# A change to a kernel

A Trainium2 kernel in Tile for eight cores. Each change is traced through the code before it is run; then its result is given, and at the end why.

## The inputs

From the reference program:

~~~python
D_MODEL = 1024
BATCH = 1
SEQ = 2048
DEPTH = 2
GRID_W = 64
CTX_LEN = 256
EPS = 1e-6
GDN_QK_HEADS = 8
GDN_V_HEADS = 16
GDN_HEAD_DIM = 128
GDN_QK_W = GDN_QK_HEADS * GDN_HEAD_DIM
GDN_V_W = GDN_V_HEADS * GDN_HEAD_DIM
GDN_QKV_W = 2 * GDN_QK_W + GDN_V_W
GDN_IN_W = GDN_QKV_W + GDN_V_W + 4 * GDN_V_HEADS
GDN_CHUNK = 64
LRU_W = D_MODEL
LRU_BLOCKS = 4
LRU_BS = LRU_W // LRU_BLOCKS
RG_C = 8.0
CONV_W = 4
CONV_LEFT = 2
N_GDN = (DEPTH + 1) // 2
N_LRU = DEPTH // 2
kernel_name = "hybrid_gdn_rglru_prefix_dit"
~~~

## The kernel

This version passes the check below. Parts that the changes do not touch are left out, as marked.

~~~python
import numpy as np
import ml_dtypes
import concourse.bass as bass
from concourse import mybir
BF = mybir.dt.bfloat16
F = mybir.dt.float32
ACT = mybir.ActivationFunctionType
OP = mybir.AluOpType
ALL = ("core_a", "core_b", "hbm")
RG = [list(range(8))]
EPS = 1e-6
NCH = 18
HALO = 259
OWN = 294
def input_shard_spec():
    return {"mod_w": (None, None, ALL), "mod_b": (None, ALL)}
NQB = 2
def _bwd_chunk(n):
    return 1 - n if n < 2 else 19 - n
def _rev(t, a, b):
    return t[:, b : (a - 1 if a else None) : -1]
def kernel(tc, ins, outs):
    nc = tc.nc
    PS = bass.MemoryType.PSUM
    bf = ml_dtypes.bfloat16
    out_dram = outs[0][0]
    pid = nc.sync.partition_id()
# ... lines 28 to 40 left out
    i16 = np.tile(np.eye(16).reshape(1, 256), (128, 1))
    cb = np.concatenate([eye, mneg.reshape(128, 512), off, ndiag, esel3, esel2, i16, off16], axis=1).astype(bf)
    cb_d = nc.inline_tensor(cb, name="cb")
    triF = (r[:, None] <= r[None, :]).astype(np.float32)
    triB = (r[:, None] >= r[None, :]).astype(np.float32)
    cf_d = nc.inline_tensor(np.concatenate([triF, triB], axis=1).astype(np.float32), name="cf")
# ... lines 47 to 52 left out
    own_d = nc.inline_tensor(own, name="own")
    from contextlib import ExitStack
    es = ExitStack()
    cp = es.enter_context(tc.tile_pool(name="const", bufs=1))
    psA = es.enter_context(tc.tile_pool(name="psA", bufs=5, space=PS))
    psS = es.enter_context(tc.tile_pool(name="psS", bufs=3, space=PS))
    def PA(dt=F, n=512):
        return psA.tile([128, n], dt, name="pa", tag="pa")
    def PG():
        return psA.tile([128, 4, 128], F, name="pg", tag="pa")
    def PSq():
        return psS.tile([128, 4, 128], F, name="pq", tag="pq")
    cbt = cp.tile([128, cb.shape[1]], BF, name="cbt")
    nc.scalar.dma_start(out=cbt[:], in_=cb_d[:])
    IDN = cbt[:, 0:128]
    MNEG = cbt[:, 128:640].rearrange("p (a b) -> p a b", a=4)
    OFF = cbt[:, 640:768]
    NDIAG = cbt[:, 768:896]
    E3 = cbt[:, 896:932]
    E2 = cbt[:, 932:968]
    cft = cp.tile([128, 256], F, name="cft")
    nc.scalar.dma_start(out=cft[:], in_=cf_d[:])
    TRIF, TRIB = cft[:, 0:128], cft[:, 128:256]
    I16 = cbt[:, 968:1224].rearrange("p (a b) -> p a b", a=16)
    OFF16 = cbt[:, 1224:1352]
    ones_f = cp.tile([128, 128], F, name="ones_f")
    nc.vector.memset(ones_f[:], 1.0)
    ones_b = cp.tile([128, 128], BF, name="ones_b")
    nc.vector.memset(ones_b[:], 1.0)
    epst = cp.tile([128, 1], F, name="epst")
    nc.vector.memset(epst[:], EPS)
    onec = cp.tile([128, 1], F, name="onec")
    nc.vector.memset(onec[:], 1.0)
    eps_on = cp.tile([128, 1], F, name="eps_on")
    nc.vector.memset(eps_on[:], 512.0 * EPS * 4.0 * EPS)
    powc = cp.tile([128, 18], F, name="powc")
    nc.gpsimd.memset(powc[:], -0.5)
    powh = cp.tile([128, 18], F, name="powh")
    nc.gpsimd.memset(powh[:], 0.5)
    P0 = cp.tile([128, 128], BF, name="P0")
    P1 = cp.tile([128, 128], BF, name="P1")
    P2 = cp.tile([128, 128], BF, name="P2")
    nc.vector.memset(P0[:], 0.0)
    nc.gpsimd.memset(P1[0:32, :], 0.0)
    nc.gpsimd.memset(P2[:], 0.0)
    def rows(src):
        return src.rearrange("a (b p) -> (a b) p", p=128)
    nc.scalar.dma_start(out=P0[0:8, :], in_=rows(ins["c"][:]))
    nc.scalar.dma_start(out=P0[8:16, :], in_=ins["c_ctx"][:].rearrange("(b p) -> b p", p=128))
    nc.scalar.dma_start(out=P0[16:22, :], in_=rows(ins["mod_b"][:]))
    nc.scalar.dma_start(out=P0[22:38, :], in_=rows(ins["norm_g"][:]))
    Pm = cp.tile([128, 256], F, name="Pm")
    Pc = cp.tile([128, 128], F, name="Pc")
    pt0 = PA(BF, 1024)
    nc.tensor.transpose(pt0[:, 0:128], P0[:], IDN)
    nc.vector.tensor_copy(Pc[:], pt0[:, 0:128])
    kk_p = es.enter_context(tc.tile_pool(name="kk", bufs=1))
    o_acc = kk_p.tile([128, NCH, 2, 128], BF, name="o_acc", tag="kA")
    zs = kk_p.tile([128, 2, NCH * 128], BF, name="zs", tag="kB")
    qT = kk_p.tile([128, NCH, 128], BF, name="qT", tag="kC")
    xT = kk_p.tile([128, 8, OWN], BF, name="xT")
    g4 = kk_p.tile([128, NCH, 4], F, name="g4")
    lw = es.enter_context(tc.tile_pool(name="lw", bufs=1))
    es1 = ExitStack()
    gp = es1.enter_context(tc.tile_pool(name="gdn", bufs=1))
    ktok = gp.tile([128, NCH, 128], BF, name="ktok")
    vtok = gp.tile([128, NCH, 2, 128], BF, name="vtok")
    kkf = gp.tile([128, NCH, 128], BF, name="kkf")
    kk16 = gp.tile([128, NCH, 128], BF, name="kk16")
    kko = gp.tile([128, NCH, 128], BF, name="kko")
    kqs = gp.tile([128, NCH, 128], BF, name="kqs")
    rk2 = gp.tile([128, NCH], F, name="rk2")
    irk = gp.tile([128, NCH], F, name="irk")
    qbd = []
    for i in range(NQB):
        t = gp.tile([128, 16, 2, 128], BF, name=f"qbd{i}")
        nc.gpsimd.memset(t[:], 0.0)
        qbd.append(t)
    Sst = [gp.tile([128, 4, 128], BF, name=f"S{i}") for i in range(2)]
    nc.vector.memset(Sst[0][:], 0.0)
    gcT3 = gp.tile([128, 2, 128], BF, name="gcT3")
    nsT3 = gp.tile([128, 2, 128], BF, name="nsT3")
    egT2 = gp.tile([128, 2, 128], BF, name="egT2")
    neg_eg = gp.tile([128, NCH, 4], F, name="neg_eg")
    kds = gp.tile([128, NCH, 4], F, name="kds")
    glx = gp.tile([128, NCH, 4], F, name="glx")
    es2 = ExitStack()
    wp = es2.enter_context(tc.tile_pool(name="win", bufs=1, side="right"))
    Wg = lw.tile([128, 8, 768], BF, name="Wg", tag="Wg")
    Wab = wp.tile([128, 8, 64], BF, name="Wab")
    Wsel = wp.tile([128, 8, 4, 2], BF, name="Wsel")
    win = ins["gdn_w_in"][0].rearrange("(k p) c -> p k c", p=128)
    hT = lw.tile([128, 8, NCH * 128], BF, name="hT", tag="big")
    diag0 = wp.tile([128, 4, 4, 128], BF, name="diag0")
    es3 = ExitStack()
    xp = es3.enter_context(tc.tile_pool(name="xp", bufs=3))
    xl = ins["x"][0].rearrange("(n p) d -> p n d", p=128)
    xts = {}
    def load_x(c0, nb):
        xt = xp.tile([128, 4, 1024], BF, name="xt", tag="xt")
        src = ins["ctx"][0].rearrange("(n p) d -> p n d", p=128) if c0 == 0 else xl[:, c0 - 2 : c0 - 2 + nb]
        nc.sync.dma_start(out=xt[:, 0:nb], in_=src)
        xts[c0] = xt
    modws = []
    for l in range(2):
        modw = xp.tile([128, 8, 384], BF, name=f"modw{l}", bufs=1)
        nc.sync.dma_start(out=modw[:], in_=ins["mod_w"][l].rearrange("(k p) c -> p k c", p=128))
        modws.append(modw)
    load_x(0, 2)
    load_x(2, 4)
    nc.sync.dma_start(out=Wg[:, :, 0:128], in_=win[:, :, bass.ds(pid * 128, 128)])
    nc.sync.dma_start(out=Wg[:, :, 128:256], in_=win[:, :, bass.ds(1024 + pid * 128, 128)])
    nc.sync.dma_start(out=Wg[:, :, 256:512], in_=win[:, :, bass.ds(2048 + pid * 256, 256)])
    gc_d = ins["gdn_conv"][0]
    gcv = gc_d[:, 0:2048].rearrange("j (s c) -> s j c", s=2)
    for sg in range(2):
        nc.sync.dma_start(out=P2[4 * sg : 4 * sg + 4, :], in_=gcv[sg][:, bass.ds(pid * 128, 128)])
    nc.sync.dma_start(out=P2[8:12, :], in_=gc_d[:, bass.ds(2048 + pid * 256, 128)])
    nc.sync.dma_start(out=P2[12:16, :], in_=gc_d[:, bass.ds(2176 + pid * 256, 128)])
    load_x(14, 4)
    nc.sync.dma_start(out=Wab[:], in_=win[:, :, 6144:6208])
    nc.sync.dma_start(out=P2[16:17, :], in_=ins["gdn_norm_g"][:])
    nc.sync.dma_start(out=P1[32:64, :], in_=rows(ins["lru_conv_w"][0]))
    nc.sync.dma_start(out=P1[64:72, :], in_=rows(ins["lru_conv_b"][:]))
    nc.sync.dma_start(out=P1[72:88, :], in_=rows(ins["lru_b_r"][0]))
    nc.sync.dma_start(out=P1[88:104, :], in_=rows(ins["lru_b_i"][0]))
    nc.sync.dma_start(out=P1[104:120, :], in_=rows(ins["lru_lambda"][0]))
    nc.sync.dma_start(out=P1[120:128, :], in_=ins["final_g"][:].rearrange("(b p) -> b p", p=128))
    owt = cp.tile([128, 34], F, name="owt")
    nc.sync.dma_start(out=owt[:], in_=own_d[bass.ds(pid, 1), :].broadcast_to([128, 34]))
    dtb = cp.tile([128, 4], BF, name="dtb")
    alg = cp.tile([128, 4], BF, name="alg")
    nc.sync.dma_start(out=dtb[:].rearrange("p (d h) -> p d h", d=2), in_=ins["gdn_dt_bias"][0][:, bass.ds(pid * 2, 2)].unsqueeze(0).broadcast_to([128, 2, 2]))
    nc.sync.dma_start(out=alg[:].rearrange("p (d h) -> p d h", d=2), in_=ins["gdn_a_log"][0][:, bass.ds(pid * 2, 2)].unsqueeze(0).broadcast_to([128, 2, 2]))
    nc.sync.dma_start(out=Wg[:, :, 512:768], in_=win[:, :, bass.ds(4096 + pid * 256, 256)])
    sct = cp.tile([128, 16], F, name="sct")
    nc.scalar.activation(sct[:], Pc[:, 0:16], ACT.Tanh, scale=0.5)
    sc2 = cp.tile([128, 16], F, name="sc2")
    nc.vector.scalar_tensor_tensor(sc2[:], sct[:], 1.0, Pc[:, 0:16], OP.add, OP.mult)
    scb = cp.tile([128, 8, 2], BF, name="scb")
    nc.vector.tensor_scalar(scb[:].rearrange("p k v -> p v k"), sc2[:].rearrange("p (v k) -> p v k", v=2), 0.5, None, OP.mult)
    pmod = PA()
    first = True
    for l in range(2):
        for t in range(3):
            o0 = t * 4 + l * 2
            for k in range(8):
                nc.tensor.matmul(pmod[:, o0 : o0 + 2], lhsT=modws[l][:, k, t * 128 : t * 128 + 128], rhs=scb[:, k, :], start=first, stop=(k == 7), skip_group_check=True)
                first = False
    mymod = cp.tile([128, 3, 2, 2], F, name="mymod")
    mb = Pc[:, 16:22].rearrange("p (l t) -> p t l", l=2).unsqueeze(3).broadcast_to([128, 3, 2, 2])
    nc.vector.tensor_tensor(mymod[:], pmod[:, 0:12].rearrange("p (t l v) -> p t l v", t=3, l=2), mb, OP.add)
    modall = cp.tile([128, 8, 12], F, name="modall")
    mymod_f = mymod[:].rearrange("p t l v -> p (t l v)")
    with tc.collective(replica_groups=RG, shared_outs=[modall[:]], sems=1) as cc:
        (recv,) = cc.sems
        inc = cc.remote_dma_broadcast_einops(modall[:], mymod_f, remote_sem=recv, repeat="R p f -> S p R f")
        cc.wait_inc(recv, inc, acquire=[modall[:]])
    MOD = modall[:].rearrange("p R (t q) -> p (R t) q", t=3)
    Gm = cp.tile([128, 8, 4], F, name="Gm")
    for l in range(2):
        ng = Pc[:, 22 + 8 * l : 30 + 8 * l].unsqueeze(2).broadcast_to([128, 8, 2])
        nc.vector.scalar_tensor_tensor(Gm[:, :, 2 * l : 2 * l + 2], MOD[:, 8:16, 2 * l : 2 * l + 2], 1.0, ng, OP.add, OP.mult)
    def SHIFT(l, v, m):
        return MOD[:, m, 2 * l + v : 2 * l + v + 1]
    def SCALE(l, v, m):
        return Gm[:, m, 2 * l + v : 2 * l + v + 1]
    def GATE(l, v, m):
        return MOD[:, 16 + m, 2 * l + v : 2 * l + v + 1]
    def param_T(i, P):
        pt = PA(BF, 1024)
        nc.tensor.transpose(pt[:, 0:128], P[:], IDN)
        nc.vector.tensor_copy(Pm[:, i * 128 : i * 128 + 128], pt[:, 0:128])
    param_T(1, P2)
    ngh = cp.tile([128, 1], F, name="ngh")
    nc.vector.tensor_scalar(ngh[:], Pm[:, 144:145], 0.5, None, OP.mult)
    for m in range(4):
        for j in range(4):
            c0 = 128 + m * 4 + j
            nc.gpsimd.tensor_scalar(diag0[:, m, j, :], IDN, Pm[:, c0 : c0 + 1], None, OP.mult)
    ssq = wp.tile([128, NCH], F, name="ssq")
    rst = wp.tile([128, NCH], F, name="rst")
    jp = es3.enter_context(tc.tile_pool(name="junk", bufs=1))
    rp = es2.enter_context(tc.tile_pool(name="raw", bufs=2, side="right"))
    def hblk(blk):
        c0, nb = blk[0], len(blk)
        v = 1 if c0 == 0 else 0
        if c0 not in xts:
            load_x(c0, nb)
        xt = xts[c0]
        for c in blk:
            if c % 2 == 0:
                jk = jp.tile([128, 1024], BF, name="jk")
                nc.scalar.activation(jk[:], xt[:, c - c0], ACT.Square, accum_out=ssq[:, c : c + 1])
            else:
                jk = jp.tile([128, 1024], BF, name="jk2")
                nc.vector.scalar_tensor_tensor(jk[:], xt[:, c - c0], 1.0, xt[:, c - c0], OP.mult, OP.mult, accum_out=ssq[:, c : c + 1])
        sl = slice(c0, c0 + nb)
        nc.vector.tensor_scalar(ssq[:, sl], ssq[:, sl], 1.0 / 1024, EPS, OP.mult, OP.add)
        nc.gpsimd.tensor_tensor(rst[:, sl], ssq[:, sl], powc[:, 0:nb], OP.pow)
        for c in blk:
            nc.vector.tensor_scalar(xt[:, c - c0], xt[:, c - c0], rst[:, c : c + 1], None, OP.mult)
        yield
        for k in range(8):
            if k % 2 == 0 and k:
                yield
            pt = PA(BF, 1024)
            for i, c in enumerate(blk):
                nc.tensor.transpose(pt[:, i * 128 : i * 128 + 128], xt[:, c - c0, k * 128 : k * 128 + 128], IDN)
            dst = hT[:, k, c0 * 128 : (c0 + nb) * 128]
            if k % 2 == 0:
                nc.vector.tensor_scalar(dst, pt[:, 0 : nb * 128], SCALE(0, v, k), SHIFT(0, v, k), OP.mult, OP.add)
            else:
                nc.scalar.activation(dst, pt[:, 0 : nb * 128], ACT.Identity, bias=SHIFT(0, v, k), scale=SCALE(0, v, k))
    def inproj(chunks, early=False):
        def PI(dt=F, n=512):
            if early:
                return psS.tile([128, n], dt, name="pi", tag="pq")
            return PA(dt, n)
        c0, nb = chunks[0], len(chunks)
# ... lines 273 to 276 left out
        raw = rp.tile([128, 4, 387], BF, name="raw")
# ... lines 278 to 288 left out
        vT = rp.tile([128, 2, 384], BF, name="vT")
        kT = rp.tile([128, 3, 128], BF, name="kT")
        for m in (1, 2, 3, 0):
# ... lines 292 to 294 left out
            th = rp.tile([128, 384], BF, name="th")
# ... lines 296 to 302 left out
            nc.vector.scalar_tensor_tensor(dst, th[:, 0:n], 1.0, ps[:, 0:n], OP.add, OP.mult)
            yield
        for i, c in enumerate(chunks):
            pt = PI(BF, 1024)
            nc.tensor.transpose(pt[:, 0:128], kT[:, i, :], IDN)
            nc.tensor.transpose(pt[:, 128:256], vT[:, 0, i * 128 : i * 128 + 128], IDN)
            nc.tensor.transpose(pt[:, 256:384], vT[:, 1, i * 128 : i * 128 + 128], IDN)
            jk = rp.tile([128, 128], BF, name="jks")
            sk = rp.tile([128, 1], F, name="sk")
            nc.scalar.activation(jk[:], pt[:, 0:128], ACT.Square, accum_out=sk[:])
            nc.vector.tensor_scalar(sk[:], sk[:], 4.0 * EPS, None, OP.add)
            nc.vector.reciprocal(rk2[:, c : c + 1], sk[:])
            nc.gpsimd.tensor_tensor(irk[:, c : c + 1], sk[:], powh[:, 0:1], OP.pow)
            nc.vector.tensor_copy(ktok[:, c, :], pt[:, 0:128])
            nc.vector.tensor_scalar(vtok[:, c].rearrange("p h d -> p (h d)"), pt[:, 128:384], irk[:, c : c + 1], None, OP.mult)
            pk = PI().rearrange("p (a b) -> p a b", a=4)
            nc.tensor.matmul(pk[:, 0, :], lhsT=kT[:, i, :], rhs=kT[:, i, :], start=True, stop=True, skip_group_check=True)
            nc.tensor.matmul(pk[:, 1, :], lhsT=kT[:, i, :], rhs=qT[:, c, :], start=False, stop=True, skip_group_check=True)
            nc.vector.scalar_tensor_tensor(kkf[:, c, :], pk[:, 0, :], rk2[:, c : c + 1], NDIAG, OP.mult, OP.mult)
            nc.scalar.activation(kqs[:, c, :], pk[:, 1, :], ACT.Copy, scale=rk2[:, c : c + 1])
            nc.vector.tensor_tensor(kko[:, c, :], kkf[:, c, :], OFF, OP.mult)
            nc.gpsimd.tensor_tensor(kk16[:, c, :], kkf[:, c, :], OFF16, OP.mult)
            yield
    tanhs = []
    def zproj(chunks):
        c0, n = chunks[0], len(chunks) * 128
        t0 = c0 * 128
        for m in range(2):
            ps = PA()
            for k in range(8):
                nc.tensor.matmul(ps[:, 0:n], lhsT=Wg[:, k, 512 + m * 128 : 640 + m * 128], rhs=hT[:, k, t0 : t0 + n], start=(k == 0), stop=(k == 7))
            th = rp.tile([128, 384], BF, name="th")
            tanhs.append(nc.scalar.activation(th[:, 0:n], ps[:, 0:n], ACT.Tanh, scale=0.5))
            nc.vector.scalar_tensor_tensor(zs[:, m, t0 : t0 + n], th[:, 0:n], 1.0, ps[:, 0:n], OP.add, OP.mult)
            nc.vector.tensor_scalar(zs[:, m, t0 : t0 + n], zs[:, m, t0 : t0 + n], ngh[:], None, OP.mult)
            yield
    Ds = {}
    GN = ((0, 2), (2, 4), (6, 4), (10, 4), (14, 4))
    scrs = {}
    xin_dma = {}
    def group_a(g, eng):
        n0, G = GN[g]
        D = dp.tile([128, 4, 4, 128], BF, name="D", bufs=3)
        Ds[g] = D
        for i in range(G):
            n = n0 + i
            u, jn = n // 9, (n % 9) * 4
            pd = PG()
            nc.tensor.matmul(pd[:], lhsT=IDN, rhs=MNEG, start=True, stop=False, skip_group_check=True)
            nc.tensor.matmul(pd[:], lhsT=nsT3[0:108, u, :], rhs=E3[0:108, jn : jn + 4].unsqueeze(2).broadcast_to([108, 4, 128]), start=False, stop=False, skip_group_check=True)
            for s in range(4):
                nc.tensor.matmul(pd[:, s, :], lhsT=E3[0:108, jn + s : jn + s + 1].broadcast_to([108, 128]), rhs=gcT3[0:108, u, :], start=False, stop=True, skip_group_check=True)
            nc.scalar.activation(D[:, i], pd[:], ACT.Exp)
            yield
        vdf = dp.tile([128, 4, G, 32], BF, name="vdf", tag="vdf")
        vdb = dp.tile([128, 2, G, 32], BF, name="vdb", tag="vdb")
        b0, b1 = sorted((_bwd_chunk(n0), _bwd_chunk(n0 + G - 1)))
        for i in range(4):
            q = slice(32 * i, 32 * i + 32)
            kf = kkf[q, n0 : n0 + G, q].unsqueeze(2).broadcast_to([32, G, 2, 32])
            kb = _rev(kkf[q], b0, b1)[:, :, q].unsqueeze(2).broadcast_to([32, G, 2, 32])
            nc.vector.tensor_tensor(vdf[q, 0:2].rearrange("p s g c -> p g s c"), D[q, 0:G, 0:2, q], kf, OP.mult)
            nc.vector.tensor_tensor(vdb[q].rearrange("p s g c -> p g s c"), D[q, 0:G, 2:4, q], kb, OP.mult)
        nc.vector.transpose(vdf[:, 2:4].rearrange("p s g c -> p (s g c)"), vdb[:].rearrange("p s g c -> p (s g c)"))
        A = 4 * G
        scr1 = nc.dram_tensor(f"scr1_{g}", [A, 4, 32, 32], BF)
        scr2 = nc.dram_tensor(f"scr2_{g}", [8, A, 2, 16, 16], BF)
        scrs[g] = scr2
        for b in range(4):
            nc.sync.dma_start(out=scr1[:, b].rearrange("a r c -> r a c"), in_=vdf[32 * b : 32 * b + 32].rearrange("p s g c -> p (s g) c"))
        NB = 8 * A
        xin = dp.tile([128, 16, 16], BF, name="xin")
        for hh in range(2):
            q = slice(16 * hh, 16 * hh + 16)
            xin_dma[g] = nc.sync.dma_start(out=xin[hh:NB:2], in_=scr1[:].rearrange("a i r c -> (a i) r c")[:, q, q])
        X = dp.tile([128, 16, 16], F, name="X")
        tmp = dp.tile([128, 16, 16], F, name="tmp")
        eng.tensor_tensor(X[0:NB], xin[0:NB], I16[0:NB], OP.add)
        for j in range(14, 0, -1):
            w = 15 - j
            eng.tensor_tensor(tmp[0:NB, 0:j, 0:w], xin[0:NB, 0:j, j : j + 1].broadcast_to([NB, j, w]), X[0:NB, j : j + 1, j + 1 : 16].broadcast_to([NB, j, w]), OP.mult)
            eng.tensor_tensor(X[0:NB, 0:j, j + 1 : 16], X[0:NB, 0:j, j + 1 : 16], tmp[0:NB, 0:j, 0:w], OP.add)
        xo = dp.tile([128, 2, 16, 16], BF, name="xo")
        hb = NB // 2
        XT = X[:].rearrange("p a b -> p b a")
        eng.tensor_copy(xo[0:hb, 0], X[0:hb])
        eng.tensor_copy(xo[0:hb, 1], XT[0:hb])
        eng.tensor_copy(xo[hb:NB, 1], X[hb:NB])
        eng.tensor_copy(xo[hb:NB, 0], XT[hb:NB])
        nc.gpsimd.dma_start(out=scr2[:].rearrange("b a m r c -> a b (m r c)"), in_=xo[0:NB].rearrange("p m r c -> p (m r c)"))
        yield
    def group_b(g):
        A = 4 * GN[g][1]
        qb = qbd[g % NQB]
        for i in range(8):
            q = slice(16 * i, 16 * i + 16)
            nc.sync.dma_start(out=qb[q, 0:A].rearrange("p a m c -> p (a m) c")[:, :, q], in_=scrs[g][i].rearrange("a m r c -> r (a m) c"))
    def pair(t, n):
        a, b = n, _bwd_chunk(n)
        st = b - a
        e = b + (1 if st > 0 else -1)
        return t[:, a : (e if e >= 0 else None) : st]
    def step(g, n):
        n0, G = GN[g]
        i = n - n0
        D = Ds[g]
# ... lines 409 to 414 left out
        def d4(t):
            return t.rearrange("p (d h) c -> p d h c", d=2)
        def b4(t):
            return pair(t, n).unsqueeze(2).broadcast_to([128, 2, 2, 128])
        Ot = sq.tile([128, 4, 128], BF, name="Ot")
        Vo = sq.tile([128, 4, 128], BF, name="Vo")
        Pt = sq.tile([128, 4, 128], BF, name="Pt", bufs=4)
# ... lines 422 to 428 left out
        zt = sq.tile([128, 4, 128], BF, name="zt")
        nc.scalar.copy(zt[:], pz[:])
        Ke = sq.tile([128, 4, 128], BF, name="Ke")
# ... lines 432 to 437 left out
        QT = sq.tile([128, 4, 128], BF, name="QT")
# ... lines 439 to 442 left out
        Qd = sq.tile([128, 4, 128], BF, name="Qd")
        nc.vector.tensor_tensor(Qd[:], pz3[:], Q16, OP.add)
        kds2 = sq.tile([128, 4], F, name="kds2")
        nc.vector.tensor_tensor(kds2[:].rearrange("p (d h) -> p d h", d=2), kds[:, n].rearrange("p (d h) -> p d h", d=2), pair(rk2, n).unsqueeze(2).broadcast_to([128, 2, 2]), OP.mult)
        Kd = sq.tile([128, 4, 128], BF, name="Kd", bufs=3)
        nc.gpsimd.tensor_tensor(d4(Kd[:]), b4(ktok), kds2[:].rearrange("p (d h) -> p d h", d=2).unsqueeze(3).broadcast_to([128, 2, 2, 128]), OP.mult)
        yield
        py = PG()
        for s in range(4):
            nc.tensor.matmul(py[:, s, :], lhsT=Vo[:, s], rhs=QT[:, s, :], start=(s == 0), stop=True, skip_group_check=True)
        yt = sq.tile([128, 4, 128], BF, name="yt")
# ... lines 454 to 456 left out
        for it in range(3):
            pq = PG()
            Qn = sq.tile([128, 4, 128], BF, name="Qn", tag="Qn", bufs=4)
# ... lines 460 to 472 left out
        wT = sq.tile([128, 4, 128], BF, name="wT")
# ... lines 474 to 477 left out
        qd = sq.tile([128, 4, 128], BF, name="qd")
# ... lines 479 to 486 left out
        ysb = sq.tile([128, 4, 128], BF, name="ysb")
# ... lines 488 to 507 left out
    def onorm(ca, cb2):
        sel = slice(ca, cb2 + 1, cb2 - ca)
        oq = fp.tile([128, 2, 2, 128], BF, name="oq")
        nc.vector.tensor_tensor(oq[:], o_acc[:, sel], o_acc[:, sel], OP.mult)
        q2 = fp.tile([128, 2, 128], BF, name="q2")
# ... lines 513 to 518 left out
        rs = fp.tile([128, 2, 2, 128], F, name="rs")
# ... lines 520 to 522 left out
        rsb = fp.tile([128, 2, 2, 128], BF, name="rsb")
# ... lines 524 to 539 left out
    def run(g):
        for _ in g:
            pass
    def mix(a, b, ra=1, rb=1):
        live = [True, True]
        while any(live):
            for q, (g, r_) in enumerate(((a, ra), (b, rb))):
                for _ in range(r_):
                    if live[q] and next(g, "end") == "end":
                        live[q] = False
    def chain(*gs):
        for g in gs:
            yield from g
    for blk in ([0, 1], [2, 3, 4, 5], [14, 15, 16, 17], [6, 7, 8, 9], [10, 11, 12, 13]):
        run(hblk(blk))
    param_T(0, P1)
    pidv = nc.vector.partition_id()
    nc.vector.tensor_copy(Wsel[:], Wab[:].rearrange("p k (g c) -> p k g c", g=4)[:, :, :, bass.ds(pidv * 2, 2)])
    pab = PA()
    first = True
# ... lines 560 to 563 left out
    gt = es3.enter_context(tc.tile_pool(name="gates", bufs=1))
    bias8 = gt.tile([128, 2, 2, 2], F, name="bias8")
    nc.vector.memset(bias8[:], 0.0)
    nc.vector.tensor_copy(bias8[:, :, 0, :], dtb[:].rearrange("p (d h) -> p d h", d=2))
    coef8 = gt.tile([128, 2, 2, 2], F, name="coef8")
    nc.vector.memset(coef8[:], -1.0)
    nc.scalar.activation(coef8[:, :, 0, :], alg[:].rearrange("p (d h) -> p d h", d=2), ACT.Exp)
    nc.vector.tensor_scalar(coef8[:, :, 0, :], coef8[:, :, 0, :], -1.0, None, OP.mult)
    sgn8 = gt.tile([128, 2, 2, 2], F, name="sgn8")
    nc.vector.memset(sgn8[:], 1.0)
    nc.vector.memset(sgn8[:, :, 1, :], -1.0)
    def f8(t):
        return t[:].rearrange("p a b c -> p (a b c)").unsqueeze(1).broadcast_to([128, NCH, 8])
    zz = gt.tile([128, NCH, 8], F, name="zz")
    nc.vector.tensor_tensor(zz[:], pab[:, 0 : NCH * 8].rearrange("p (c e) -> p c e", e=8), f8(sgn8), OP.mult)
    nc.vector.tensor_tensor(zz[:], zz[:], f8(bias8), OP.add)
    az = gt.tile([128, NCH, 8], F, name="az")
    nc.vector.scalar_tensor_tensor(az[:], zz[:], -1.0, zz[:], OP.mult, OP.min)
    ez = gt.tile([128, NCH, 8], F, name="ez")
    nc.scalar.activation(ez[:], az[:], ACT.Exp)
    lamn = gt.tile([128, 16], F, name="lamn")
    LAM = Pm[:, 104:120]
    nc.vector.scalar_tensor_tensor(lamn[:], LAM, -1.0, LAM, OP.mult, OP.min)
    nc.scalar.activation(lamn[:], lamn[:], ACT.Exp)
    lz = gt.tile([128, NCH, 8], F, name="lz")
    nc.scalar.activation(lz[:], ez[:], ACT.Ln, bias=onec[:])
    sp4 = cp.tile([128, 16], F, name="sp4")
    nc.scalar.activation(sp4[:], lamn[:], ACT.Ln, bias=onec[:])
    lmx = gt.tile([128, 16], F, name="lmx")
    nc.vector.tensor_scalar(lmx[:], LAM, -1.0, 0.0, OP.mult, OP.max)
    nc.vector.tensor_tensor(sp4[:], sp4[:], lmx[:], OP.add)
    nsp4 = cp.tile([128, 16], F, name="nsp4")
# ... lines 596 to 599 left out
    lbs = gt.tile([128, NCH, 4], F, name="lbs")
# ... lines 601 to 609 left out
    gcs = gt.tile([128, NCH * 4], F, name="gcs")
    nc.vector.tensor_copy(gcs[:], pcs[:, 0:72])
    gtot = gt.tile([128, NCH * 4], F, name="gtot")
    nc.vector.tensor_copy(gtot[:], pcs[:, 72:144])
    lbf = lbs[:].rearrange("p n s -> p (n s)")
    nsv = gt.tile([128, NCH * 4], F, name="nsv")
    nc.vector.tensor_tensor(nsv[:], lbf, gcs[:], OP.subtract)
    kdt = gt.tile([128, NCH * 4], F, name="kdt")
    nc.vector.tensor_tensor(kdt[:], nsv[:], gtot[:], OP.add)
    egt = gt.tile([128, NCH * 4], F, name="egt")
# ... lines 620 to 623 left out
    def split_T(srcf, parts, dstT):
        st = gt.tile([128, 2, parts, 36], BF, name="spl", tag="spl", bufs=2)
        cur = srcf
        for i in range(parts):
            s3 = cur.rearrange("p (u c) -> p u c", u=2)
            nc.vector.tensor_copy(st[:, :, i, :], s3)
            if i + 1 < parts:
                nx = gt.tile([128, NCH * 4], F, name="nx", tag="nx", bufs=2)
                nc.vector.tensor_tensor(nx[:].rearrange("p (u c) -> p u c", u=2), s3, st[:, :, i, :], OP.subtract)
                cur = nx[:]
        K = parts * 36
# ... lines 635 to 642 left out
    dp = es1.enter_context(tc.tile_pool(name="dp", bufs=2, reuse_waits="tile"))
    sq = es1.enter_context(tc.tile_pool(name="seq", bufs=2, reuse_waits="tile"))
# ... lines 645 to 654 left out
    def tail():
        yield from inproj([6, 7])
        yield from inproj([12, 13])
        yield from inproj([8, 9])
        yield from inproj([10, 11])
        ip_done.append(1)
        fillers.append(chain(group_a(2, nc.gpsimd), group_a(3, nc.gpsimd)))
        for blk in zall:
            yield from zproj(blk)
    def ctx_halo():
        for h in range(2):
            nc.vector.tensor_copy(sendb[:, 1:8, h, HALO : HALO + 2], sendb[:, 0:7, h, HALO + 32 : HALO + 34])
            nc.gpsimd.tensor_copy(sendb[:, 0:7, h, HALO + 34 : HALO + 35], sendb[:, 1:8, h, HALO + 2 : HALO + 3])
        yield
    def xtrans():
        for m in range(8):
            pt = PA(BF, 1024)
            sl = slice(m * 128, m * 128 + 128)
            nc.tensor.transpose(pt[:, 0:128], xo_t[:, 0, sl], IDN)
            nc.tensor.transpose(pt[:, 128:256], xo_t[:, 1, sl], IDN)
            nc.tensor.transpose(pt[:, 256:294], xo_t[0:38, 2, sl], IDN[0:38, 0:38])
            nc.any.tensor_copy(xT[:, m, 2:258], pt[:, 0:256])
            nc.any.tensor_copy(xT[:, m, 0:2], pt[:, 256:258])
            nc.any.tensor_copy(xT[:, m, 258:294], pt[:, 258:294])
            yield
# ... lines 680 to 686 left out
    b_want = []
    b_done = {0, 1}
    fillers = []
    while nstep < 18 or live or norms or fillers:
# ... lines 691 to 693 left out
        for L in list(live):
            n = L[0]
            if next(L[1], "end") == "end":
                live.remove(L)
                if n >= 10:
                    norms.append(onorm(_bwd_chunk(n), n))
                continue
            L[2] += 1
            if L[2] == 1 and n == 5:
                fillers.append(group_a(4, nc.gpsimd))
            if L[2] == 3 and n == 1:
                b_want.append(2)
            if L[2] == 3 and n in (5, 9):
                b_want.append(grp[n] + 2)
        while b_want and b_want[0] in scrs:
            b_done.add(b_want[0])
            group_b(b_want.pop(0))
        for _ in range(0 if zdone else (4 if not ip_done else 1)):
            if next(z, "end") == "end":
                zdone = True
                es2.close()
                Wo0 = lw.tile([128, 16, 1024], BF, name="Wo0", tag="big")
# ... lines 716 to 719 left out
                op = es4.enter_context(tc.tile_pool(name="own", bufs=1, reuse_waits="tile"))
                xo_t = lw.tile([128, 3, 1024], BF, name="xo_t", tag="Wg")
# ... lines 722 to 730 left out
                sendb = op.tile([128, 8, 2, OWN], BF, name="sendb")
# ... lines 732 to 736 left out
                fp = es4.enter_context(tc.tile_pool(name="fin", bufs=2, reuse_waits="tile"))
# ... lines 738 to 750 left out
    rcv = lw.tile([128, 8, 2 * OWN], BF, name="rcv", tag="Wg")
# ... lines 752 to 759 left out
    lw2 = es.enter_context(tc.tile_pool(name="lw2", bufs=1, reuse_waits="tile"))
    Wi1 = lw2.tile([128, 8, 2048], BF, name="Wi1", tag="Wi1")
    wi1_d = ins["lru_w_in"][0].rearrange("(k p) c -> p k c", p=128)
    Wri = lw2.tile([128, 2, 2, 4, 2, 256], BF, name="Wri")
    Wo1 = lw2.tile([128, 8, 1024], BF, name="Wo1")
    gbc = lw2.tile([128, 1024], BF, name="gbc")
# ... lines 766 to 774 left out
    diag1 = lw2.tile([128, 8, 4, 128], BF, name="diag1")
# ... lines 776 to 778 left out
    hp = es.enter_context(tc.tile_pool(name="hp", bufs=1, reuse_waits="tile"))
    f1 = es.enter_context(tc.tile_pool(name="f1", bufs=2, reuse_waits="tile"))
    x1T = kk_p.tile([128, 8, OWN], F, name="x1T", tag="kA")
    x1q = hp.tile([128, 8, OWN], BF, name="x1q", tag="u4")
    for m in range(8):
        ps = PA()
        for k in range(16):
            nc.tensor.matmul(ps[:, 0:OWN], lhsT=Wo0[:, k, m * 128 : m * 128 + 128], rhs=rcv[:, k // 2, (k % 2) * OWN : (k % 2) * OWN + OWN], start=(k == 0), stop=(k == 15))
        nc.vector.scalar_tensor_tensor(x1T[:, m, 0:HALO], ps[:, 0:HALO], GATE(0, 0, m), xT[:, m, 0:HALO], OP.mult, OP.add)
        nc.vector.scalar_tensor_tensor(x1T[:, m, HALO:OWN], ps[:, HALO:OWN], GATE(0, 1, m), xT[:, m, HALO:OWN], OP.mult, OP.add)
        nc.scalar.activation(x1q[:, m], x1T[:, m], ACT.Square)
    pn = PG()
    pnf = pn[:].rearrange("p a b -> p (a b)")
    for m in range(8):
        nc.tensor.matmul(pnf[:, 0:OWN], lhsT=ones_b[:], rhs=x1q[:, m], start=(m == 0), stop=(m == 7))
    rs1 = hp.tile([128, OWN], F, name="rs1")
    nc.scalar.activation(rs1[:], pnf[:, 0:OWN], ACT.Ln, bias=epst[:], scale=1.0 / 1024)
    nc.scalar.activation(rs1[:], rs1[:], ACT.Exp, scale=-0.5)
    h1 = hp.tile([128, 8, OWN], BF, name="h1")
    for m in range(8):
        for v, sl in ((0, slice(0, HALO)), (1, slice(HALO, OWN))):
            nc.vector.scalar_tensor_tensor(h1[:, m, sl], x1T[:, m, sl], SCALE(1, v, m), rs1[:, sl], OP.mult, OP.mult)
            nc.vector.tensor_scalar(h1[:, m, sl], h1[:, m, sl], SHIFT(1, v, m), None, OP.add)
    xb = hp.tile([128, 8, OWN], BF, name="xb")
    xc = kk_p.tile([128, 8, 288], BF, name="xc", tag="kC")
    hbr = cp.tile([128, 32], F, name="hbr")
    nc.vector.tensor_scalar(hbr[:], Pm[:, 72:104], 0.5, None, OP.mult)
    gp2 = es.enter_context(tc.tile_pool(name="gp2", bufs=2, reuse_waits="tile"))
    avbv = lw.tile([128, 2, 2, 8, 288], F, name="avbv", tag="big")
    av = avbv[:, 0]
    bv = avbv[:, 1]
    tl = bv
    thi = kk_p.tile([128, 2, 8, 288], BF, name="thi", tag="kB")
    rsum = cp.tile([128, 2, 2, 8], F, name="rsum")
    for nblk in range(4):
        mp = slice(2 * nblk, 2 * nblk + 2)
        for m in (2 * nblk, 2 * nblk + 1):
            ps = PA()
            for k in range(8):
                nc.tensor.matmul(ps[:, 0:OWN], lhsT=Wi1[:, k, m * 128 : m * 128 + 128], rhs=h1[:, k], start=(k == 0), stop=(k == 7))
            nc.vector.tensor_copy(xb[:, m], ps[:, 0:OWN])
        for sl in (slice(0, 2), slice(HALO, HALO + 2)):
            nc.vector.tensor_scalar(xb[:, mp, sl], xb[:, mp, sl], owt[:, 0:1], None, OP.mult)
        for sl in (slice(258, 259), slice(OWN - 1, OWN)):
            nc.vector.tensor_scalar(xb[:, mp, sl], xb[:, mp, sl], owt[:, 1:2], None, OP.mult)
        for m in (2 * nblk, 2 * nblk + 1):
            ps = PSq().rearrange("p a b -> p (a b)")
            for j in range(4):
                nc.tensor.matmul(ps[:, 0:256], lhsT=diag1[:, m, j, :], rhs=xb[:, m, j : j + 256], start=(j == 0), stop=False, skip_group_check=True)
                nc.tensor.matmul(ps[:, 256:288], lhsT=diag1[:, m, j, :], rhs=xb[:, m, HALO + j : HALO + j + 32], start=False, stop=(j == 3), skip_group_check=True)
            nc.vector.tensor_scalar(xc[:, m], ps[:, 0:288], Pm[:, 64 + m : 65 + m], None, OP.add)
        for m in (2 * nblk, 2 * nblk + 1):
            mo = m % 2
            for d in range(2):
                e = d * 8 + m
                for gate in range(2):
                    ps = PA()
                    for k in range(2):
                        nc.tensor.matmul(ps[:, 0:288], lhsT=Wri[:, gate, d, nblk, k, mo * 128 : mo * 128 + 128], rhs=xc[:, 2 * nblk + k], start=(k == 0), stop=(k == 1))
                    bb = hbr[:, gate * 16 + e : gate * 16 + e + 1]
                    if gate == 0:
                        thr = gp2.tile([128, 288], F, name="thr", bufs=3)
                        nc.scalar.activation(thr[:], ps[:, 0:288], ACT.Tanh, bias=bb, scale=0.5, accum_out=rsum[:, d, 1, m : m + 1])
                        nc.vector.tensor_reduce(rsum[:, d, 0, m : m + 1], thr[:, 256:288], mybir.AxisListType.X, OP.add)
                        nc.scalar.activation(av[:, d, m], thr[:], ACT.Exp, bias=nsp4[:, e : e + 1], scale=nsp4[:, e : e + 1])
                        last = nc.scalar.activation(tl[:, d, m], thr[:], ACT.Tanh, bias=sp4[:, e : e + 1], scale=sp4[:, e : e + 1])
                    else:
                        last = nc.scalar.activation(thi[:, d, m], ps[:, 0:288], ACT.Tanh, bias=bb, scale=0.5)
                a2 = gp2.tile([128, 288], F, name="a2")
                nc.gpsimd.tensor_tensor(a2[:], av[:, d, m], av[:, d, m], OP.mult)
                nc.vector.scalar_tensor_tensor(tl[:, d, m], a2[:], 1.0, tl[:, d, m], OP.add, OP.mult)
                nc.vector.scalar_tensor_tensor(thi[:, d, m], thi[:, d, m], 1.0, xc[:, m], OP.add, OP.mult)
    gz = hp.tile([128, 8, 256], BF, name="gz", tag="u3")
    for m in range(8):
        ps = PSq().rearrange("p a b -> p (a b)")
        for k in range(8):
            nc.tensor.matmul(ps[:, 0:256], lhsT=Wi1[:, k, 1024 + m * 128 : 1152 + m * 128], rhs=h1[:, k, 2:258], start=(k == 0), stop=(k == 7))
        th = f1.tile([128, 256], F, name="th1")
        last = nc.scalar.activation(th[:], ps[:, 0:256], ACT.Tanh, scale=0.5)
        nc.gpsimd.tensor_scalar(th[:], th[:], 0.25, 0.25, OP.mult, OP.add)
        nc.vector.tensor_tensor(gz[:, m], th[:], ps[:, 0:256], OP.mult)
    nc.vector.tensor_tensor(rsum[:, :, 1], rsum[:, :, 1], rsum[:, :, 0], OP.subtract)
    nc.vector.tensor_scalar(rsum[:, :, 1], rsum[:, :, 1], 256.0, None, OP.add)
    nc.vector.tensor_scalar(rsum[:, :, 0], rsum[:, :, 0], 32.0, None, OP.add)
    summ = hp.tile([128, 2, 2, 8, 2], F, name="summ")
    for seg in range(2):
# ... lines 865 to 867 left out
    hv = lw2.tile([128, 2, 8, 288], F, name="hv", tag="Wi1")
# ... lines 869 to 882 left out
    sall = hp.tile([128, 8, 64], F, name="sall")
# ... lines 884 to 889 left out
    hin = hp.tile([128, 2, 8], F, name="hin")
    for d in range(2):
        Aq = gp2.tile([128, 8, 2, 8], F, name="Aq")
        Hq = gp2.tile([128, 8, 2, 8], F, name="Hq")
# ... lines 894 to 898 left out
        st = gp2.tile([128, 8, 16], F, name="st")
# ... lines 900 to 903 left out
    for d in range(2):
        e = 0 if d == 0 else 255
        t1 = gp2.tile([128, 8], F, name="t1")
        nc.vector.tensor_tensor(t1[:], av[:, d, :, e], hin[:, d, :], OP.mult)
        nc.vector.tensor_tensor(bv[:, d, :, e], bv[:, d, :, e], t1[:], OP.add)
    yv = hp.tile([128, 8, 256], BF, name="yv")
# ... lines 910 to 915 left out
    fallb = lw.tile([128, 2, 8, 1024], BF, name="fallb", tag="big")
# ... lines 917 to 920 left out
    for t in range(2):
        x2b = hp.tile([128, 8, 128], BF, name=f"x2b{t}")
        x2q = hp.tile([128, 8, 128], BF, name=f"x2q{t}")
# ... lines 924 to 931 left out
        rs2 = hp.tile([128, 1], F, name=f"rs2{t}")
        nc.vector.tensor_scalar(rs2[:], pn[:, 0, 0:1], 1.0 / 1024, EPS, OP.mult, OP.add)
        nc.gpsimd.tensor_tensor(rs2[:], rs2[:], powc[:, 0:1], OP.pow)
        pt = psS.tile([128, 1024], BF, name="ptf", tag="pq")
        for m in range(8):
            nc.tensor.transpose(pt[:, m * 128 : m * 128 + 128], x2b[:, m], IDN)
        fin = hp.tile([128, 1024], BF, name=f"fin{t}")
# ... lines 939 to 948 left out
~~~

## The check

Each version is built for the chip and then run in the instruction-level simulator with its race detector on. The run must end, and the outputs must be finite and agree with the reference within bounds. A version can fail by a data race, a semaphore race, a deadlock, NaN or inf, wrong values, a read of memory that it has not written, or a refusal by the build. The simulator fills memory that was never written with NaN and refuses most reads of bytes that still belong to an earlier tile. Tile gives a tile its slot at its first write; tiles of one tag take their slots in the order in which the code first writes them, while other ready work may be reordered; a deadlock over slots is found when the kernel is built.

## Change 1, to the kernel above

~~~diff
--- before.py
+++ after.py
@@ -63,7 +63,6 @@
     def PSq():
         return psS.tile([128, 4, 128], F, name="pq", tag="pq")
     cbt = cp.tile([128, cb.shape[1]], BF, name="cbt")
-    nc.scalar.dma_start(out=cbt[:], in_=cb_d[:])
     IDN = cbt[:, 0:128]
     MNEG = cbt[:, 128:640].rearrange("p (a b) -> p a b", a=4)
     OFF = cbt[:, 640:768]
@@ -71,7 +70,6 @@
     E3 = cbt[:, 896:932]
     E2 = cbt[:, 932:968]
     cft = cp.tile([128, 256], F, name="cft")
-    nc.scalar.dma_start(out=cft[:], in_=cf_d[:])
     TRIF, TRIB = cft[:, 0:128], cft[:, 128:256]
     I16 = cbt[:, 968:1224].rearrange("p (a b) -> p a b", a=16)
     OFF16 = cbt[:, 1224:1352]
@@ -101,6 +99,7 @@
     nc.scalar.dma_start(out=P0[8:16, :], in_=ins["c_ctx"][:].rearrange("(b p) -> b p", p=128))
     nc.scalar.dma_start(out=P0[16:22, :], in_=rows(ins["mod_b"][:]))
     nc.scalar.dma_start(out=P0[22:38, :], in_=rows(ins["norm_g"][:]))
+    nc.scalar.dma_start(out=cbt[:], in_=cb_d[:])
     Pm = cp.tile([128, 256], F, name="Pm")
     Pc = cp.tile([128, 128], F, name="Pc")
     pt0 = PA(BF, 1024)
@@ -115,8 +114,9 @@
     lw = es.enter_context(tc.tile_pool(name="lw", bufs=1))
     es1 = ExitStack()
     gp = es1.enter_context(tc.tile_pool(name="gdn", bufs=1))
-    ktok = gp.tile([128, NCH, 128], BF, name="ktok")
-    vtok = gp.tile([128, NCH, 2, 128], BF, name="vtok")
+    kvt = gp.tile([128, NCH, 3, 128], BF, name="kvt")
+    ktok = kvt[:, :, 0, :]
+    vtok = kvt[:, :, 1:3, :]
     kkf = gp.tile([128, NCH, 128], BF, name="kkf")
     kk16 = gp.tile([128, NCH, 128], BF, name="kk16")
     kko = gp.tile([128, NCH, 128], BF, name="kko")
@@ -160,31 +160,6 @@
         modws.append(modw)
     load_x(0, 2)
     load_x(2, 4)
-    nc.sync.dma_start(out=Wg[:, :, 0:128], in_=win[:, :, bass.ds(pid * 128, 128)])
-    nc.sync.dma_start(out=Wg[:, :, 128:256], in_=win[:, :, bass.ds(1024 + pid * 128, 128)])
-    nc.sync.dma_start(out=Wg[:, :, 256:512], in_=win[:, :, bass.ds(2048 + pid * 256, 256)])
-    gc_d = ins["gdn_conv"][0]
-    gcv = gc_d[:, 0:2048].rearrange("j (s c) -> s j c", s=2)
-    for sg in range(2):
-        nc.sync.dma_start(out=P2[4 * sg : 4 * sg + 4, :], in_=gcv[sg][:, bass.ds(pid * 128, 128)])
-    nc.sync.dma_start(out=P2[8:12, :], in_=gc_d[:, bass.ds(2048 + pid * 256, 128)])
-    nc.sync.dma_start(out=P2[12:16, :], in_=gc_d[:, bass.ds(2176 + pid * 256, 128)])
-    load_x(14, 4)
-    nc.sync.dma_start(out=Wab[:], in_=win[:, :, 6144:6208])
-    nc.sync.dma_start(out=P2[16:17, :], in_=ins["gdn_norm_g"][:])
-    nc.sync.dma_start(out=P1[32:64, :], in_=rows(ins["lru_conv_w"][0]))
-    nc.sync.dma_start(out=P1[64:72, :], in_=rows(ins["lru_conv_b"][:]))
-    nc.sync.dma_start(out=P1[72:88, :], in_=rows(ins["lru_b_r"][0]))
-    nc.sync.dma_start(out=P1[88:104, :], in_=rows(ins["lru_b_i"][0]))
-    nc.sync.dma_start(out=P1[104:120, :], in_=rows(ins["lru_lambda"][0]))
-    nc.sync.dma_start(out=P1[120:128, :], in_=ins["final_g"][:].rearrange("(b p) -> b p", p=128))
-    owt = cp.tile([128, 34], F, name="owt")
-    nc.sync.dma_start(out=owt[:], in_=own_d[bass.ds(pid, 1), :].broadcast_to([128, 34]))
-    dtb = cp.tile([128, 4], BF, name="dtb")
-    alg = cp.tile([128, 4], BF, name="alg")
-    nc.sync.dma_start(out=dtb[:].rearrange("p (d h) -> p d h", d=2), in_=ins["gdn_dt_bias"][0][:, bass.ds(pid * 2, 2)].unsqueeze(0).broadcast_to([128, 2, 2]))
-    nc.sync.dma_start(out=alg[:].rearrange("p (d h) -> p d h", d=2), in_=ins["gdn_a_log"][0][:, bass.ds(pid * 2, 2)].unsqueeze(0).broadcast_to([128, 2, 2]))
-    nc.sync.dma_start(out=Wg[:, :, 512:768], in_=win[:, :, bass.ds(4096 + pid * 256, 256)])
     sct = cp.tile([128, 16], F, name="sct")
     nc.scalar.activation(sct[:], Pc[:, 0:16], ACT.Tanh, scale=0.5)
     sc2 = cp.tile([128, 16], F, name="sc2")
@@ -201,13 +176,41 @@
                 first = False
     mymod = cp.tile([128, 3, 2, 2], F, name="mymod")
     mb = Pc[:, 16:22].rearrange("p (l t) -> p t l", l=2).unsqueeze(3).broadcast_to([128, 3, 2, 2])
-    nc.vector.tensor_tensor(mymod[:], pmod[:, 0:12].rearrange("p (t l v) -> p t l v", t=3, l=2), mb, OP.add)
+    mmi = nc.vector.tensor_tensor(mymod[:], pmod[:, 0:12].rearrange("p (t l v) -> p t l v", t=3, l=2), mb, OP.add)
     modall = cp.tile([128, 8, 12], F, name="modall")
     mymod_f = mymod[:].rearrange("p t l v -> p (t l v)")
     with tc.collective(replica_groups=RG, shared_outs=[modall[:]], sems=1) as cc:
         (recv,) = cc.sems
         inc = cc.remote_dma_broadcast_einops(modall[:], mymod_f, remote_sem=recv, repeat="R p f -> S p R f")
         cc.wait_inc(recv, inc, acquire=[modall[:]])
+    with tc.issue_after(mmi.ins):
+        nc.vector.memset(Wg[:, :, 0:1], 0.0)
+    nc.sync.dma_start(out=Wg[:, :, 0:128], in_=win[:, :, bass.ds(pid * 128, 128)])
+    nc.sync.dma_start(out=Wg[:, :, 128:256], in_=win[:, :, bass.ds(1024 + pid * 128, 128)])
+    nc.sync.dma_start(out=Wg[:, :, 256:512], in_=win[:, :, bass.ds(2048 + pid * 256, 256)])
+    gc_d = ins["gdn_conv"][0]
+    gcv = gc_d[:, 0:2048].rearrange("j (s c) -> s j c", s=2)
+    for sg in range(2):
+        nc.sync.dma_start(out=P2[4 * sg : 4 * sg + 4, :], in_=gcv[sg][:, bass.ds(pid * 128, 128)])
+    nc.sync.dma_start(out=P2[8:12, :], in_=gc_d[:, bass.ds(2048 + pid * 256, 128)])
+    nc.sync.dma_start(out=P2[12:16, :], in_=gc_d[:, bass.ds(2176 + pid * 256, 128)])
+    load_x(14, 4)
+    nc.sync.dma_start(out=cft[:], in_=cf_d[:])
+    nc.sync.dma_start(out=Wab[:], in_=win[:, :, 6144:6208])
+    nc.sync.dma_start(out=P2[16:17, :], in_=ins["gdn_norm_g"][:])
+    nc.sync.dma_start(out=P1[32:64, :], in_=rows(ins["lru_conv_w"][0]))
+    nc.sync.dma_start(out=P1[64:72, :], in_=rows(ins["lru_conv_b"][:]))
+    nc.sync.dma_start(out=P1[72:88, :], in_=rows(ins["lru_b_r"][0]))
+    nc.sync.dma_start(out=P1[88:104, :], in_=rows(ins["lru_b_i"][0]))
+    nc.sync.dma_start(out=P1[104:120, :], in_=rows(ins["lru_lambda"][0]))
+    nc.sync.dma_start(out=P1[120:128, :], in_=ins["final_g"][:].rearrange("(b p) -> b p", p=128))
+    owt = cp.tile([128, 34], F, name="owt")
+    nc.sync.dma_start(out=owt[:], in_=own_d[bass.ds(pid, 1), :].broadcast_to([128, 34]))
+    dtb = cp.tile([128, 4], BF, name="dtb")
+    alg = cp.tile([128, 4], BF, name="alg")
+    nc.sync.dma_start(out=dtb[:].rearrange("p (d h) -> p d h", d=2), in_=ins["gdn_dt_bias"][0][:, bass.ds(pid * 2, 2)].unsqueeze(0).broadcast_to([128, 2, 2]))
+    nc.sync.dma_start(out=alg[:].rearrange("p (d h) -> p d h", d=2), in_=ins["gdn_a_log"][0][:, bass.ds(pid * 2, 2)].unsqueeze(0).broadcast_to([128, 2, 2]))
+    nc.sync.dma_start(out=Wg[:, :, 512:768], in_=win[:, :, bass.ds(4096 + pid * 256, 256)])
     MOD = modall[:].rearrange("p R (t q) -> p (R t) q", t=3)
     Gm = cp.tile([128, 8, 4], F, name="Gm")
     for l in range(2):
@@ -223,13 +226,6 @@
         pt = PA(BF, 1024)
         nc.tensor.transpose(pt[:, 0:128], P[:], IDN)
         nc.vector.tensor_copy(Pm[:, i * 128 : i * 128 + 128], pt[:, 0:128])
-    param_T(1, P2)
-    ngh = cp.tile([128, 1], F, name="ngh")
-    nc.vector.tensor_scalar(ngh[:], Pm[:, 144:145], 0.5, None, OP.mult)
-    for m in range(4):
-        for j in range(4):
-            c0 = 128 + m * 4 + j
-            nc.gpsimd.tensor_scalar(diag0[:, m, j, :], IDN, Pm[:, c0 : c0 + 1], None, OP.mult)
     ssq = wp.tile([128, NCH], F, name="ssq")
     rst = wp.tile([128, NCH], F, name="rst")
     jp = es3.enter_context(tc.tile_pool(name="junk", bufs=1))
@@ -313,8 +309,8 @@
             nc.vector.tensor_scalar(sk[:], sk[:], 4.0 * EPS, None, OP.add)
             nc.vector.reciprocal(rk2[:, c : c + 1], sk[:])
             nc.gpsimd.tensor_tensor(irk[:, c : c + 1], sk[:], powh[:, 0:1], OP.pow)
-            nc.vector.tensor_copy(ktok[:, c, :], pt[:, 0:128])
-            nc.vector.tensor_scalar(vtok[:, c].rearrange("p h d -> p (h d)"), pt[:, 128:384], irk[:, c : c + 1], None, OP.mult)
+            nc.vector.tensor_copy(kvt[:, c].rearrange("p a d -> p (a d)"), pt[:, 0:384])
+            nc.gpsimd.tensor_tensor(vtok[:, c], vtok[:, c], irk[:, c : c + 1].unsqueeze(2).broadcast_to([128, 2, 128]), OP.mult)
             pk = PI().rearrange("p (a b) -> p a b", a=4)
             nc.tensor.matmul(pk[:, 0, :], lhsT=kT[:, i, :], rhs=kT[:, i, :], start=True, stop=True, skip_group_check=True)
             nc.tensor.matmul(pk[:, 1, :], lhsT=kT[:, i, :], rhs=qT[:, c, :], start=False, stop=True, skip_group_check=True)
@@ -382,6 +378,8 @@
             w = 15 - j
             eng.tensor_tensor(tmp[0:NB, 0:j, 0:w], xin[0:NB, 0:j, j : j + 1].broadcast_to([NB, j, w]), X[0:NB, j : j + 1, j + 1 : 16].broadcast_to([NB, j, w]), OP.mult)
             eng.tensor_tensor(X[0:NB, 0:j, j + 1 : 16], X[0:NB, 0:j, j + 1 : 16], tmp[0:NB, 0:j, 0:w], OP.add)
+            if j % 2 == 0:
+                yield
         xo = dp.tile([128, 2, 16, 16], BF, name="xo")
         hb = NB // 2
         XT = X[:].rearrange("p a b -> p b a")
@@ -552,6 +550,14 @@
             yield from g
     for blk in ([0, 1], [2, 3, 4, 5], [14, 15, 16, 17], [6, 7, 8, 9], [10, 11, 12, 13]):
         run(hblk(blk))
+        if blk[0] == 2:
+            param_T(1, P2)
+            ngh = cp.tile([128, 1], F, name="ngh")
+            nc.vector.tensor_scalar(ngh[:], Pm[:, 144:145], 0.5, None, OP.mult)
+            for m in range(4):
+                for j in range(4):
+                    c0 = 128 + m * 4 + j
+                    nc.gpsimd.tensor_scalar(diag0[:, m, j, :], IDN, Pm[:, c0 : c0 + 1], None, OP.mult)
     param_T(0, P1)
     pidv = nc.vector.partition_id()
     nc.vector.tensor_copy(Wsel[:], Wab[:].rearrange("p k (g c) -> p k g c", g=4)[:, :, :, bass.ds(pidv * 2, 2)])
@@ -796,9 +802,9 @@
     nc.scalar.activation(rs1[:], rs1[:], ACT.Exp, scale=-0.5)
     h1 = hp.tile([128, 8, OWN], BF, name="h1")
     for m in range(8):
-        for v, sl in ((0, slice(0, HALO)), (1, slice(HALO, OWN))):
-            nc.vector.scalar_tensor_tensor(h1[:, m, sl], x1T[:, m, sl], SCALE(1, v, m), rs1[:, sl], OP.mult, OP.mult)
-            nc.vector.tensor_scalar(h1[:, m, sl], h1[:, m, sl], SHIFT(1, v, m), None, OP.add)
+        nc.vector.tensor_tensor(h1[:, m], x1T[:, m], rs1[:], OP.mult)
+        nc.scalar.activation(h1[:, m, 0:HALO], h1[:, m, 0:HALO], ACT.Identity, bias=SHIFT(1, 0, m), scale=SCALE(1, 0, m))
+        nc.vector.tensor_scalar(h1[:, m, HALO:OWN], h1[:, m, HALO:OWN], SCALE(1, 1, m), SHIFT(1, 1, m), OP.mult, OP.add)
     xb = hp.tile([128, 8, OWN], BF, name="xb")
     xc = kk_p.tile([128, 8, 288], BF, name="xc", tag="kC")
     hbr = cp.tile([128, 32], F, name="hbr")
@@ -810,7 +816,7 @@
     tl = bv
     thi = kk_p.tile([128, 2, 8, 288], BF, name="thi", tag="kB")
     rsum = cp.tile([128, 2, 2, 8], F, name="rsum")
-    for nblk in range(4):
+    def xpart(nblk):
         mp = slice(2 * nblk, 2 * nblk + 2)
         for m in (2 * nblk, 2 * nblk + 1):
             ps = PA()
@@ -827,6 +833,8 @@
                 nc.tensor.matmul(ps[:, 0:256], lhsT=diag1[:, m, j, :], rhs=xb[:, m, j : j + 256], start=(j == 0), stop=False, skip_group_check=True)
                 nc.tensor.matmul(ps[:, 256:288], lhsT=diag1[:, m, j, :], rhs=xb[:, m, HALO + j : HALO + j + 32], start=False, stop=(j == 3), skip_group_check=True)
             nc.vector.tensor_scalar(xc[:, m], ps[:, 0:288], Pm[:, 64 + m : 65 + m], None, OP.add)
+    lasts = []
+    def gpart(nblk):
         for m in (2 * nblk, 2 * nblk + 1):
             mo = m % 2
             for d in range(2):
@@ -841,13 +849,19 @@
                         nc.scalar.activation(thr[:], ps[:, 0:288], ACT.Tanh, bias=bb, scale=0.5, accum_out=rsum[:, d, 1, m : m + 1])
                         nc.vector.tensor_reduce(rsum[:, d, 0, m : m + 1], thr[:, 256:288], mybir.AxisListType.X, OP.add)
                         nc.scalar.activation(av[:, d, m], thr[:], ACT.Exp, bias=nsp4[:, e : e + 1], scale=nsp4[:, e : e + 1])
-                        last = nc.scalar.activation(tl[:, d, m], thr[:], ACT.Tanh, bias=sp4[:, e : e + 1], scale=sp4[:, e : e + 1])
+                        lasts.append(nc.scalar.activation(tl[:, d, m], thr[:], ACT.Tanh, bias=sp4[:, e : e + 1], scale=sp4[:, e : e + 1]))
                     else:
-                        last = nc.scalar.activation(thi[:, d, m], ps[:, 0:288], ACT.Tanh, bias=bb, scale=0.5)
+                        lasts.append(nc.scalar.activation(thi[:, d, m], ps[:, 0:288], ACT.Tanh, bias=bb, scale=0.5))
                 a2 = gp2.tile([128, 288], F, name="a2")
                 nc.gpsimd.tensor_tensor(a2[:], av[:, d, m], av[:, d, m], OP.mult)
                 nc.vector.scalar_tensor_tensor(tl[:, d, m], a2[:], 1.0, tl[:, d, m], OP.add, OP.mult)
                 nc.vector.scalar_tensor_tensor(thi[:, d, m], thi[:, d, m], 1.0, xc[:, m], OP.add, OP.mult)
+    xpart(0)
+    xpart(1)
+    for nblk in range(4):
+        gpart(nblk)
+        if nblk + 2 < 4:
+            xpart(nblk + 2)
     gz = hp.tile([128, 8, 256], BF, name="gz", tag="u3")
     for m in range(8):
         ps = PSq().rearrange("p a b -> p (a b)")
~~~

### Trace

1. Hunks in order.
 - `cbt` DMA moves below the four `P0` loads; the `cft` DMA leaves the scalar queue.
 - `ktok` and `vtok` become views of `kvt` [128, 18, 3, 128].
 - The sync loads of `Wg`, `P1`, `P2`, `Wab`, `owt`, `dtb`, `alg` move below the collective. The `cft` load joins them, and a memset of `Wg[:, :, 0:1]` under `tc.issue_after(mmi.ins)` precedes them.
 - `param_T(1, P2)`, `ngh` and `diag0` move after the hblk run whose block starts at 2.
 - inproj: one copy of 384 columns into `kvt`, then a GpSimd scale of `vtok` in place.
 - group_a: a `yield` in the j loop at even j.
 - h1: the multiply by `rs1`, then an affine on ScalarE (0:259) and VectorE (259:294).
 - The nblk loop splits into `xpart` and `gpart`; `lasts` is added.

2. `cbt`, `cft`. The first reader of `cbt` is `nc.tensor.transpose(pt0[:, 0:128], P0[:], IDN)`, which still follows the moved DMA. The printed lines above it only make views. `cft` is named through TRIF/TRIB, with no printed use before the gates section, and its load now precedes the hblk runs. Both are written before use.

3. Delayed loads. Could the sync queue wait in a circle? The `Wg` DMA of columns 0:128 waits for the memset (WAW on column 0), and the memset follows `mmi`. `mmi` needs `pmod`, which needs `modws` (loaded on sync earlier) and `scb` (from P0 by the scalar queue). None of these needs `Wg`. xt has 3 slots: load_x(0), load_x(2), load_x(14) fill them, and blocks 6 and 10 load inside hblk after earlier blocks are read. The circle does not exist. A strided bf16 memset in SBUF is an ordinary VectorE write.

4. `param_T(1, P2)` after block 2. P2 is wholly memset, then partly loaded, before this point. hblk reads neither `ngh` nor `diag0`; their readers are inproj and zproj. Line 645 to 654 is left out, but it sits after the hblk loop. `ngh` is assigned on the second trip of the loop, so the name exists for zproj. Closed.

5. `kvt`. The old layout put k in pt columns 0:128 and v in 128:384; `kvt[:, c]` flattened is 384 contiguous elements, so slot 0 takes k and slots 1:3 take the two v heads. The scale is `irk[:, c : c + 1].unsqueeze(2).broadcast_to([128, 2, 128])`: [128,1,1] widened to [128,2,128]. All GpSimd operands are in SBUF, as the Trainium skill's PSUM page requires of GpSimd. The copy is written first and the scale reads it; Tile orders them. v is rounded to bf16 once more, a small relative change. `b4(ktok)` slices an access pattern with a possibly negative step; `_rev(kkf[q], b0, b1)` already slices one that way. Readers of `vtok` in step are left out. Nothing printed breaks.

6. group_a yields. Order of events inside one generator, before: G yields (one per chunk, after each Exp), then one uninterrupted stretch containing `scrs[g] = scr2`, the scr1 DMAs, xin loads, the j loop, xo, and `nc.gpsimd.dma_start(out=scr2[:]...)`, then the last yield. After: j runs 14, 13, ..., 1; `if j % 2 == 0: yield` fires at j = 14, 12, 10, 8, 6, 4, 2, which is seven stops. All seven lie after `scrs[g] = scr2` and before the DMA that writes scr2.

7. Does anything read `scrs` as a sign that the write has been traced? Yes: `while b_want and b_want[0] in scrs:` then `group_b(b_want.pop(0))`, and group_b traces `nc.sync.dma_start(out=qb[...], in_=scrs[g][i]...)`. So the question is whether b_want's head can be g while group_a(g) stands at one of the seven stops.

8. Count for g = 2. `b_want.append(2)` happens when step n = 1 has advanced three times. group_a(2) enters only when tail passes its four inproj calls: `fillers.append(chain(group_a(2, nc.gpsimd), group_a(3, nc.gpsimd)))`. Each inproj yields twice for each of the 4 m and once per chunk, 2 chunks: 10, so 40 for four. z is advanced `4 if not ip_done`, so the filler is appended on about the 11th trip of the while loop. Group 2 has G = 4, so its first four nexts are the Exp chunks; the fifth next sets `scrs[2]` and stops at j = 14.

9. Where is step 1 by then? The lines that start steps (within 691 to 693) and those that advance fillers are left out, so exact trips cannot be given. Each live step advances once per trip, so step 1 reaches L[2] == 3 within three trips, the one in which it starts included. If it starts in the first few trips, `b_want = [2]` is waiting well before the fifth next of group_a(2). The printed gate `b_done = {0, 1}` shows that steps of groups 0 and 1 need no group_b from this loop, so step 1 (group 0) is not held by group 2.

10. At the trip where `scrs[2]` appears with 2 waiting in b_want, the while test is true. group_b(2) traces eight DMA reads of `scr2_2`, a DRAM tensor made by `nc.dram_tensor` a moment earlier. The write from `xo` is still seven nexts away. Tile tracks dependences in the order of tracing: the reads have no earlier writer, and the later write is held only as a write after read. The DMAs therefore bring unwritten DRAM into `qbd[0]` (2 % NQB = 0), partitions 16i to 16i+15, whatever the schedule.

11. Could a lucky schedule avoid this? Only if 2 entered b_want after all of group_a(2)'s stops. Group 3 (`n` = 5, third stage) and group 4 (appended at n = 5 first stage, wanted at n = 9 third stage) add further windows. In the old code the window had zero length, so the name in `scrs` was a sound sign.

12. What shows first? The scr2 tensor is separate per g, so no earlier bytes are there. Never-written memory holds NaN, and the bf16 NaN goes through the DMA into qb and then into step 6's matmuls. The DMA is ordered against the later write, so it is not a race; it adds no wait that cannot be met, so it is not a hang.

13. h1: `tensor_tensor(h1[:, m], x1T[:, m], rs1[:])`, then x·SCALE + SHIFT over 0:259 on ScalarE and 259:294 on VectorE, with v = 0 and v = 1 as before. Both per-partition scalars are F. The two ranges are disjoint and cover 294. The algebra is the same, with one bf16 rounding moved.

14. xpart/gpart order: xpart(0), xpart(1), gpart(0), xpart(2), gpart(1), xpart(3), gpart(2), gpart(3). gpart(n) reads `xc[:, 2n + k]`, written by xpart(n) before it each time. `last` is still assigned in the gz loop. Closed.

15. Weighing: every hunk but one closes. The yields split the publishing of `scrs[g]` from the write of scr2, and the consumer tests only the publishing. The residual doubt is the left-out loop timing. The forecast is NaN from unwritten DRAM scratch entering `qbd[0]` through group_b(2); naming it as a read of unwritten memory is the near alternative.

Verdict before the run: it produces NaN or inf (chance of passing: 10 in 100).

### Result

The version produced NaN or inf.

~~~text
concourse.bass_interp.WorkerFailure: Worker process crashed during simulation: 1 (exit code 1), 2 (exit code 1), 3 (exit code 1), 4 (exit code 1), 5 (exit code 1), 6 (exit code 1), 7 (exit code 1), 8 (exit code 1)
Worker 1 raised bass_rust.NonfiniteError: scr2_2 has 8192 nan elements, 100%
(The other workers' errors are in this exception's `raised`, and on stderr.)
~~~

## Trying a fix

Step 10 of the trace found this fault. `scr2_2` is group 2's scratch, and 8192 = 16·2·16·16 is the single slice `scrs[2][0]` that `group_b(2)` reads first. `scrs[g] = scr2` has to follow the DMA that writes `scr2`; this serves groups 3 and 4 too.

~~~diff
--- before.py
+++ after.py
@@ -364,5 +364,4 @@
         scr1 = nc.dram_tensor(f"scr1_{g}", [A, 4, 32, 32], BF)
         scr2 = nc.dram_tensor(f"scr2_{g}", [8, A, 2, 16, 16], BF)
-        scrs[g] = scr2
         for b in range(4):
             nc.sync.dma_start(out=scr1[:, b].rearrange("a r c -> r a c"), in_=vdf[32 * b : 32 * b + 32].rearrange("p s g c -> p (s g) c"))
@@ -389,4 +388,5 @@
         eng.tensor_copy(xo[hb:NB, 0], XT[hb:NB])
         nc.gpsimd.dma_start(out=scr2[:].rearrange("b a m r c -> a b (m r c)"), in_=xo[0:NB].rearrange("p m r c -> p (m r c)"))
+        scrs[g] = scr2
         yield
     def group_b(g):
~~~

No yield stands between the DMA and the entry in `scrs`, so `group_b` always traces its eight reads after the write. The seven yields remain. `group_b` moves later by seven nexts, and steps of groups 2 to 4 are likely held by `b_done`. No space is added. The left-out filler loop, and interleaved generators on the two-slot `dp` tiles, are the remaining risk, together with faults that the NaN hid. A pass is likely. Chance of passing: 85 in 100.

The patched version passed the check.

The run confirms that the patched version passes the check, with no second fault behind the first; it was not run on a chip. The patch cures the fault and keeps the seven yields. "`group_b` moves later by seven nexts" is false as a fixed count: a test at a later stop leaves fewer. The forecast's word on `b_done` rests on left-out lines. The other hunks passed only together, none alone.

## Why change 1 failed

The rule comes from the code and the message: Tile orders a read after a write only if the write is traced first. In the passing kernel the early `scrs[g] = scr2` was harmless, because no `yield` stood between it and the DMA that writes `scr2`. A chip would be harmed too: its emitted reads would not wait for the write, and whatever the DRAM scratch held would go into `qbd[0]` as data (not run).

The trace in hindsight. The forecast was right. Steps 6, 7 and 10 decided it: seven stops, the name tested, reads traced before the write. The seven stops recount correctly; step 10's seven nexts hold only if the test fell at the j = 14 stop, which the printed lines do not settle. Step 12 is false in "goes through the DMA into qb and then into step 6's matmuls": the error names the source, `scr2_2`, so the run stopped there. Step 11's "Only if 2 entered b_want after all of group_a(2)'s stops" holds if no more than seven nexts of group_a(2) fall between two tests, and the lines that advance fillers are left out. Steps 8 and 9 rested on left-out lines for what z holds and when step 1 starts; step 4 guessed at readers of `diag0` in inproj. Step 5 is false in "v is rounded to bf16 once more": `pt` is already bf16 (`PI(BF, 1024)`), so the copy into `kvt` is exact and the scale rounds once, as before. The failing run settles that 2 was wanted during the stops, and the patched version that the order of tracing was the whole fault.

To carry over. When a yield is added inside a generator that builds instructions, check every name it publishes before the yield and every test of that name elsewhere: the write behind the name must be traced before a consumer can be let through.
